# Ordering of PSUM reads between ScalarE and VectorE, handover of the split gate weights, and repacking of the projection weights with fewer SP waits in a two-layer encoder

A Trainium2 kernel in raw Bass, reviewed for correctness before it was run.

## The reference

~~~python
import math
import jax, jax.numpy as jnp
from jax import lax
import numpy as np
D_MODEL = 1024
BATCH = 1
SEQ = 256
DEPTH = 2
GRID_W = 64
HEAD_DIM = 64
ATTN_HEADS = 8
ATTN_KV_HEADS = 2
ATTN_WIDTH = ATTN_HEADS * HEAD_DIM
KV_WIDTH = ATTN_KV_HEADS * HEAD_DIM
HY_HEADS = 4
HY_WIDTH = HY_HEADS * HEAD_DIM
HY_ORDER = 2
FN_GROUPS = 4
FN_WIDTH = FN_GROUPS * HEAD_DIM
D_MIX = ATTN_WIDTH + HY_WIDTH + FN_WIDTH
HY_PROJ = (HY_ORDER + 1) * HY_WIDTH
IN_COLS = ATTN_WIDTH + 2 * KV_WIDTH + HY_PROJ + FN_WIDTH
Q_BLOCK = 128
ROPE_THETA = 10000.0
SHORT_CONV = 3
HY_BANDS = 8
HY_POS_FEATS = 1 + 2 * HY_BANDS
HY_FILTER_WIDTH = 64
HY_FILTERS = HY_ORDER * 2 * HY_WIDTH
HY_FAST_DECAY_PCT = 0.3
HY_SLOW_DECAY_PCT = 1.5
HY_DECAY_TARGET = 1e-2
PEER_KEYS = 128
PEER_EXPERTS = PEER_KEYS * PEER_KEYS
PEER_HEADS = 8
PEER_DK = 256
PEER_TOPK = 16
PEER_TOKEN_BLOCK = 128
EPS = 1e-6
kernel_name = 'hybrid_attn_hyena_fnet_peer_encoder'
def rmsnorm(x, g):
    xf = x.astype(jnp.float32)
    y = xf * lax.rsqrt(jnp.mean(xf * xf, axis=-1, keepdims=True) + EPS)
    return (y * g.astype(jnp.float32)).astype(x.dtype)
def axial_rope_tables(L):
    rows_n = L // GRID_W
    row = jnp.repeat(jnp.arange(rows_n), GRID_W).astype(jnp.float32)
    col = jnp.tile(jnp.arange(GRID_W), rows_n).astype(jnp.float32)
    n_freq = HEAD_DIM // 4
    inv = ROPE_THETA ** (-jnp.arange(n_freq, dtype=jnp.float32) / n_freq)
    ang = jnp.stack([row[:, None] * inv, col[:, None] * inv], axis=1)
    return jnp.cos(ang), jnp.sin(ang)
def apply_axial_rope(x, cos, sin):
    B, L, H, _ = x.shape
    xr = x.astype(jnp.float32).reshape(B, L, H, 2, 2, HEAD_DIM // 4)
    c = cos[None, :, None]
    s = sin[None, :, None]
    x1, x2 = xr[..., 0, :], xr[..., 1, :]
    out = jnp.stack([x1 * c - x2 * s, x2 * c + x1 * s], axis=-2)
    return out.reshape(B, L, H, HEAD_DIM).astype(x.dtype)
def attention_group(q, k, v, q_g, k_g, cos, sin):
    B, L, _ = q.shape
    rep = ATTN_HEADS // ATTN_KV_HEADS
    q = apply_axial_rope(rmsnorm(q.reshape(B, L, ATTN_HEADS, HEAD_DIM), q_g), cos, sin)
    k = apply_axial_rope(rmsnorm(k.reshape(B, L, ATTN_KV_HEADS, HEAD_DIM), k_g), cos, sin)
    v = v.reshape(B, L, ATTN_KV_HEADS, HEAD_DIM)
    n_blk = L // Q_BLOCK
    qb = q.reshape(B, n_blk, Q_BLOCK, ATTN_KV_HEADS, rep, HEAD_DIM).transpose(1, 0, 2, 3, 4, 5)
    scale = HEAD_DIM ** -0.5
    def block(qi):
        s = jnp.einsum('bqgrd,bkgd->bgrqk', qi, k).astype(jnp.float32) * scale
        p = jax.nn.softmax(s, axis=-1).astype(v.dtype)
        return jnp.einsum('bgrqk,bkgd->bqgrd', p, v)
    out = lax.map(block, qb)
    return out.transpose(1, 0, 2, 3, 4, 5).reshape(B, L, ATTN_WIDTH)
def short_conv(u, w, b):
    L = u.shape[1]
    pad = SHORT_CONV // 2
    up = jnp.pad(u, ((0, 0), (pad, pad), (0, 0)))
    y = b
    for j in range(SHORT_CONV):
        y = y + up[:, j:j + L] * w[j]
    return y
def hyena_filter_spectra(L, w1, b1, f1, w2, b2, f2, w3):
    t = jnp.linspace(0.0, 1.0, L, dtype=jnp.float32)[:, None]
    bands = jnp.arange(1, HY_BANDS + 1, dtype=jnp.float32)
    ang = 2.0 * math.pi * t * bands
    z = jnp.concatenate([t, jnp.sin(ang), jnp.cos(ang)], axis=-1)
    h = jnp.sin(f1 * (z @ w1.astype(jnp.float32) + b1))
    h = jnp.sin(f2 * (h @ w2.astype(jnp.float32) + b2))
    h = (h @ w3.astype(jnp.float32)).reshape(L, HY_ORDER, 2, HY_WIDTH)
    rates = jnp.linspace(-math.log(HY_DECAY_TARGET) / HY_SLOW_DECAY_PCT,
                         -math.log(HY_DECAY_TARGET) / HY_FAST_DECAY_PCT, HY_WIDTH, dtype=jnp.float32)
    h = h * jnp.exp(-t[:, :, None, None] * rates)
    h = h * lax.rsqrt(jnp.sum(h * h, axis=(0, 2), keepdims=True) + EPS)
    fwd, bwd = h[:, :, 0], h[:, :, 1]
    k_full = jnp.concatenate([fwd, jnp.zeros_like(fwd[:1]), bwd[1:][::-1]], axis=0)
    return jnp.fft.rfft(k_full, n=2 * L, axis=0)
def long_conv(u, kf, bias):
    L = u.shape[1]
    uf = jnp.fft.rfft(u, n=2 * L, axis=1)
    y = jnp.fft.irfft(uf * kf[None], n=2 * L, axis=1)[:, :L]
    return y + u * bias
def hyena_group(proj, conv_w, conv_b, kf, bias):
    u = short_conv(proj, conv_w, conv_b).astype(jnp.float32)
    v, x1, x2 = jnp.split(u, HY_ORDER + 1, axis=-1)
    z = v
    for n, gate in enumerate((x1, x2)):
        z = gate * long_conv(z, kf[:, n], bias[n].astype(jnp.float32))
    return z
def fourier_group(u, w, b):
    B, L, _ = u.shape
    ug = u.astype(jnp.float32).reshape(B, L, FN_GROUPS, HEAD_DIM)
    f = jnp.fft.fft2(ug, axes=(1, 3), norm='ortho').real
    y = jnp.einsum('blgd,gde->blge', f, w.astype(jnp.float32)).reshape(B, L, FN_WIDTH)
    return y + b.astype(jnp.float32)
def peer(x, w_query, sub_keys, u_tab, v_tab):
    B, L, D = x.shape
    T = B * L
    xt = x.reshape(T, D)
    q = (xt @ w_query).reshape(T, PEER_HEADS, 2, PEER_DK // 2)
    s = jnp.einsum('thpd,phkd->thpk', q, sub_keys).astype(jnp.float32)
    s_top, i_top = lax.top_k(s, PEER_TOPK)
    cand = (s_top[:, :, 0, :, None] + s_top[:, :, 1, None, :]).reshape(T, PEER_HEADS, PEER_TOPK * PEER_TOPK)
    cand_idx = (i_top[:, :, 0, :, None] * PEER_KEYS + i_top[:, :, 1, None, :]).reshape(T, PEER_HEADS, PEER_TOPK * PEER_TOPK)
    best, pos = lax.top_k(cand, PEER_TOPK)
    idx = jnp.take_along_axis(cand_idx, pos, axis=-1)
    g = jax.nn.softmax(best, axis=-1)
    n_blk = T // PEER_TOKEN_BLOCK
    def block(args):
        xb, ib, gb = args
        ue = jnp.take(u_tab, ib, axis=0)
        a = jax.nn.gelu(jnp.einsum('thkd,td->thk', ue, xb).astype(jnp.float32), approximate=False)
        ve = jnp.take(v_tab, ib, axis=0)
        return jnp.einsum('thk,thkd->td', (gb * a).astype(ve.dtype), ve)
    out = lax.map(block, (xt.reshape(n_blk, PEER_TOKEN_BLOCK, D),
                          idx.reshape(n_blk, PEER_TOKEN_BLOCK, PEER_HEADS, PEER_TOPK),
                          g.reshape(n_blk, PEER_TOKEN_BLOCK, PEER_HEADS, PEER_TOPK)))
    return out.reshape(B, L, D).astype(x.dtype)
def setup_inputs(seed: int = 0) -> dict:
    key = jax.random.key(seed)
    ks = jax.random.split(key, 32)
    def nrm(k, shape, scale):
        return jax.random.normal(k, shape, jnp.float32) * scale
    def gain(k, shape):
        return 1.0 + 0.02 * jax.random.normal(k, shape, jnp.float32)
    return {
        'x': nrm(ks[0], (BATCH, SEQ, D_MODEL), 1.0),
        'norm1_g': gain(ks[1], (DEPTH, D_MODEL)),
        'w_in': nrm(ks[2], (DEPTH, D_MODEL, IN_COLS), D_MODEL ** -0.5),
        'q_norm_g': gain(ks[3], (DEPTH, HEAD_DIM)),
        'k_norm_g': gain(ks[4], (DEPTH, HEAD_DIM)),
        'hy_conv_w': nrm(ks[5], (DEPTH, SHORT_CONV, HY_PROJ), SHORT_CONV ** -0.5),
        'hy_conv_b': nrm(ks[6], (DEPTH, HY_PROJ), 0.02),
        'hy_w1': nrm(ks[7], (DEPTH, HY_POS_FEATS, HY_FILTER_WIDTH), HY_POS_FEATS ** -0.5),
        'hy_b1': nrm(ks[8], (DEPTH, HY_FILTER_WIDTH), 0.02),
        'hy_freq1': gain(ks[9], (DEPTH, HY_FILTER_WIDTH)),
        'hy_w2': nrm(ks[10], (DEPTH, HY_FILTER_WIDTH, HY_FILTER_WIDTH), HY_FILTER_WIDTH ** -0.5),
        'hy_b2': nrm(ks[11], (DEPTH, HY_FILTER_WIDTH), 0.02),
        'hy_freq2': gain(ks[12], (DEPTH, HY_FILTER_WIDTH)),
        'hy_w3': nrm(ks[13], (DEPTH, HY_FILTER_WIDTH, HY_FILTERS), HY_FILTER_WIDTH ** -0.5),
        'hy_bias': nrm(ks[14], (DEPTH, HY_ORDER, HY_WIDTH), 0.1),
        'fn_w': nrm(ks[15], (DEPTH, FN_GROUPS, HEAD_DIM, HEAD_DIM), HEAD_DIM ** -0.5),
        'fn_b': nrm(ks[16], (DEPTH, FN_WIDTH), 0.02),
        'mix_norm_g': gain(ks[17], (DEPTH, D_MIX)),
        'w_out': nrm(ks[18], (DEPTH, D_MIX, D_MODEL), D_MIX ** -0.5),
        'norm2_g': gain(ks[19], (DEPTH, D_MODEL)),
        'peer_w_query': nrm(ks[20], (DEPTH, D_MODEL, PEER_HEADS * PEER_DK), D_MODEL ** -0.5),
        'peer_sub_keys': nrm(ks[21], (DEPTH, 2, PEER_HEADS, PEER_KEYS, PEER_DK // 2), (PEER_DK // 2) ** -0.5),
        'peer_u': nrm(ks[22], (DEPTH, PEER_EXPERTS, D_MODEL), D_MODEL ** -0.5),
        'peer_v': nrm(ks[23], (DEPTH, PEER_EXPERTS, D_MODEL), PEER_HEADS ** -0.5),
        'final_g': gain(ks[24], (D_MODEL,)),
    }
def reference(x, norm1_g, w_in, q_norm_g, k_norm_g, hy_conv_w, hy_conv_b, hy_w1, hy_b1, hy_freq1,
              hy_w2, hy_b2, hy_freq2, hy_w3, hy_bias, fn_w, fn_b, mix_norm_g, w_out, norm2_g,
              peer_w_query, peer_sub_keys, peer_u, peer_v, final_g):
    L = x.shape[1]
    cos, sin = axial_rope_tables(L)
    o_k = ATTN_WIDTH
    o_v = o_k + KV_WIDTH
    o_h = o_v + KV_WIDTH
    o_f = o_h + HY_PROJ
    for l in range(DEPTH):
        h = rmsnorm(x, norm1_g[l])
        p = h @ w_in[l]
        a = attention_group(p[..., :o_k], p[..., o_k:o_v], p[..., o_v:o_h],
                            q_norm_g[l], k_norm_g[l], cos, sin)
        kf = hyena_filter_spectra(L, hy_w1[l], hy_b1[l], hy_freq1[l], hy_w2[l], hy_b2[l],
                                  hy_freq2[l], hy_w3[l])
        y = hyena_group(p[..., o_h:o_f], hy_conv_w[l], hy_conv_b[l], kf, hy_bias[l])
        f = fourier_group(p[..., o_f:], fn_w[l], fn_b[l])
        g = mix_norm_g[l]
        mixed = jnp.concatenate([
            rmsnorm(a, g[:ATTN_WIDTH]),
            rmsnorm(y.astype(x.dtype), g[ATTN_WIDTH:ATTN_WIDTH + HY_WIDTH]),
            rmsnorm(f.astype(x.dtype), g[ATTN_WIDTH + HY_WIDTH:]),
        ], axis=-1)
        x = x + mixed @ w_out[l]
        x = x + peer(rmsnorm(x, norm2_g[l]), peer_w_query[l], peer_sub_keys[l], peer_u[l], peer_v[l])
    return rmsnorm(x, final_g)
_drawn_inputs = setup_inputs
def setup_inputs(seed=0):
    import zlib
    import numpy as np
    out = dict(_drawn_inputs(seed))
    spreads = {}
    factors = {'hy_freq2': 2.676, 'final_g': 2.815}
    for name, (base, spread) in spreads.items():
        noise = np.random.default_rng([zlib.crc32(name.encode()), seed]).standard_normal(out[name].shape)
        drawn = base * np.exp(spread * noise) if base else spread * noise
        out[name] = __import__('jax').numpy.asarray(drawn.astype(out[name].dtype))
    for name, factor in factors.items():
        out[name] = (out[name] * factor).astype(out[name].dtype)
    return out
~~~

## The kernel before

This version failed with a data race:

~~~text
PsumBankConflict: PSUM bank conflict (core 0): DVE READ(ps) and the earlier Activation READ(ps) both use PSUM bank 4, partitions 0-31, and nothing orders them: the earlier instruction is Activation instruction #8 and engine DVE is only synchronized with Activation instructions through #7. Two engines may not access one 2048-byte PSUM bank within the same 32-partition quadrant at the same time, reads included and whether or not their bytes overlap (here partitions 0-127 on Activation and 0-127 on DVE): the bank is one single-ported RAM per partition and the hardware does not arbitrate. On trn2 the NEFF runs to completion and NRT reports TRAINIUM_NC_ERROR_TYPE_PSUM_COLLISION (NRT_EXEC_COMPLETED_WITH_ERR, code 1004), a colliding read can return corrupted data and a colliding Activation or DVE write is mostly dropped; measured for every pairing of a PE write, an Activation read or write and a DVE read or write in one block, clean across quadrants and across banks. Order the two with a semaphore wait, or put them on different banks. (neuron-cc's scheduler fences such pairs, in a pass concourse does not run; Tile serializes the accesses to each PSUM bank.)
Prior Instruction I-3627 : ACT Activation out=[dt.float32r@x_hi_set+256:[[2048, 128], [1, 256]]] in=[dt.float32@ps_set+2304:[[4096, 128], [1, 256]], 0, dt.float32@pv_set+1:[[58, 128], [1, 1]], 0] func=ActivationFunctionType.Copy  update:S[h_hi]++1
[cut]
~~~

Parts that the change does not touch are left out, as marked.

~~~python
from contextlib import ExitStack
import concourse.bass as bass
from concourse import mybir
ALU = mybir.AluOpType
ACT = mybir.ActivationFunctionType
AX = mybir.AxisListType
F32 = mybir.dt.float32
F32R = mybir.dt.float32r
U32 = mybir.dt.uint32
P = 128
DEPTH = 2
SEQ = 256
D = 1024
TB = SEQ // P
DT = D // P
HEAD = 64
HEADS, KV_HEADS = 8, 2
A_W, KV_W, HY_W, FN_W = 512, 128, 256, 256
QKV = A_W + 2 * KV_W
CT = (3 * HY_W + FN_W) // P
IN_COLS = QKV + CT * P
PH, KEYS, TOPK = 8, 128, 16
HP = 2 * PH
PICKS = PH * TOPK
EPS = 1e-6
NEG = -3.0e38
INV_2PI = 0.15915494309189535
ROUND = 12582912.0
TWO_PI = (6.28125, 0.0019350051879882812, 3.019916050561733e-07)
SIN_MAX = 3.1415925
PV = {"g1": 0, "g2": 8, "gm": 16, "cw": 24, "cb": 42, "hb": 48, "fb": 52, "b1": 54, "f1": 55, "b2": 56, "f2": 57}
PV_N = 58
PM = {"w1": 0, "w2": 64, "w3": 128, "fw": 1152}
PM_N = 1408
KC = {"ident": 0, "iota": 128, "ones": 256, "cos": 384, "sin": 512, "neg_half": 640, "not_first": 641, "iota16": 642}
KC_N = 658
CF = {"z": 0, "decay": 256, "sin0": 768, "cosn": 1280, "bc": 1536, "bs": 1664}
CF_N = 1792
CD = {"cos": 0, "sin": 512, "icos": 1024, "isin": 1536, "fc": 2048, "fs": 2560}
CD_N = 3072
FILTER_C, FILTER_M = 0, 1792
DFT, GAIN_QK = 3200, 6272
LOADED_AHEAD = 6912
SINE, FILT, FILT_SQ, F_SUM, F_DIF, F_RN = 6912, 7936, 9984, 12032, 13056, 14080
PROBS, PROBS_T, MIXED_SQ = 6912, 9984, 0
TAPS = 9984
SPEC = 14592
ROPE_TAB = 17152
XN = 19712
P_QKV, P_T, FN_U = 21760, 23296, 24844
CONV, Z_T, ROPE, QN = 25356, 26892, 27404, 28684
Q_T, K_T, FN_P = 29964, 30988, 31500
QUERY_T = 0
SUBKEYS = SPEC
CAND, EQ, SCORES = 24576, 26624, 28672
GUARD = 96
A0, B0, O0, Q0, U0, V0, TILES = 0, 8, 16, 24, 40, 168, 296
OUT_ORDER = (6, 7, 4, 5, 0, 1, 2, 3)
EARLY = 40
LO_POOL = 2 * (O0 + 8) + 2 * EARLY
LO_DVE = 2 * TILES - LO_POOL
DVE_STEPS = 51
class Signal:
    def __init__(self, sem, per_layer):
        self.sem, self.per_layer = sem, per_layer
def at(signal, layer, count):
    return signal.sem, layer * signal.per_layer + count
def hybrid_encoder(nc, x_in, w_in, w_out, w_query, sub_keys, tab_u, tab_v, pvec, pmat, gain_qk, kconst, cfilter,
                   cdft, final_g, out):
    with ExitStack() as ctx:
        def sb(name, shape, dt=F32):
            return ctx.enter_context(nc.sbuf_tensor(name, shape, dt))
        def sig(name, per_layer):
            return Signal(ctx.enter_context(nc.semaphore(name)), per_layer)
        work = sb("work", [P, P, SEQ])
        x = sb("x", [P, TB, D])
        x_hi = sb("x_hi", [P, DT, SEQ], F32R)
        x_lo = sb("x_lo", [P, DT, SEQ], F32R)
        raw = sb("raw", [P, 4, D])
        tab_hi = sb("tab_hi", [P, 2, D], F32R)
        tab_lo = sb("tab_lo", [P, 2, D], F32R)
        w_hi = sb("w_hi", [P, 2, SEQ], F32R)
        w_lo = sb("w_lo", [P, 2, SEQ], F32R)
# ... lines 84 to 89 left out
        ps = ctx.enter_context(nc.psum_tensor("ps", [P, 8, 512], F32))
# ... lines 91 to 271 left out
                return lo_pool, 2 * n + h + 1
            return lo_dve, 2 * (n - Q0) + h + 1
        LO_U = 2 * (U0 - Q0 - EARLY)
        LO_V = 2 * (V0 - Q0 - EARLY)
        LO_E = 2 * Q0
        @block.sync
        def _(sp):
            def load_params(layer):
                sp.dma_start(pv[:, :], pvec[layer, :, :]).then_inc(params_in.sem, 16)
                sp.dma_start(fc, cfilter[:, :]).then_inc(params_in.sem, 16)
                sp.dma_start(fm[:, 0:704], pmat[layer, :, 0:704]).then_inc(params_in.sem, 16)
                sp.dma_start(fm[:, 704:1408], pmat[layer, :, 704:1408]).then_inc(params_in.sem, 16)
                sp.dma_start(dft, cdft[:, :]).then_inc(dft_in.sem, 16)
                sp.dma_start(gqk, gain_qk[layer, :, :]).then_inc(gqk_in.sem, 16)
            def load_channels(layer, k):
                sp.dma_start(raw[:, k % 4, :], w_in[layer, k * P:(k + 1) * P, QKV:IN_COLS])\
                  .then_inc(raw_in[k % 4].sem, 16)
            sp.dma_start(x[:, :, :], x_in.rearrange("(b p) d -> p b d", p=P)).then_inc(x_landed.sem, 16)
            sp.dma_start(kc[:, :], kconst[:, :]).then_inc(const_in.sem, 16)
            load_params(0)
            for k in range(4):
                load_channels(0, k)
            with sp.Fori(0, DEPTH) as l:
                def slot_free(n):
                    sp.wait_ge(*at(hi_done, l, 2 * (n - 3)))
                    signal, count = lo_count(n - 4, 1)
                    sp.wait_ge(*at(signal, l, count))
                for k in range(4, DT):
                    slot_free(A0 + k)
                    load_channels(l, k)
                for k in range(DT):
                    slot_free(B0 + k)
                    sp.dma_start(raw[:, k % 4, 0:QKV], w_in[l, k * P:(k + 1) * P, 0:QKV]).then_inc(raw_in[k % 4].sem, 16)
                for n, c in enumerate(OUT_ORDER):
                    slot_free(O0 + n)
                    sp.dma_start(raw[:, n % 4, :], w_out[l, c * P:(c + 1) * P, :]).then_inc(raw_in[n % 4].sem, 16)
                for n in range(16):
                    slot_free(Q0 + n)
                    if n == 4:
                        sp.wait_ge(*at(hyena_done, l, 2))
                        sp.dma_start(subk, sub_keys[l, :, :]).then_inc(subk_in.sem, 16)
                    k, c = n // 2, n % 2
                    sp.dma_start(raw[:, n % 4, :], w_query[l, k * P:(k + 1) * P, c * D:(c + 1) * D])\
                      .then_inc(raw_in[n % 4].sem, 16)
                for n in range(4):
                    slot_free(U0 + n)
                    sp.dma_start(raw[:, n, :], tab_u[l, n, :, :]).then_inc(raw_in[n].sem, 16)
                def stream(i, table, start, signal, offset):
                    for s in range(4):
                        j = i * 4 + s
                        sp.wait_ge(*at(hi_done, l, j * 2 + 2 * start - 6))
                        sp.wait_ge(*at(signal, l, j * 2 + offset - 6))
                        sp.dma_start(raw[:, s, :], table[l, j, :, :]).then_inc(raw_in[s].sem, 16)
                with sp.Fori(1, EARLY // 4 + 1) as i:
                    stream(i, tab_u, U0, lo_pool, LO_E)
                with sp.Fori(EARLY // 4 + 1, 32) as i:
                    stream(i, tab_u, U0, lo_dve, LO_U)
                with sp.Fori(0, 12) as i:
                    stream(i, tab_v, V0, lo_dve, LO_V)
                following = (l + 1) % DEPTH
                sp.wait_ge(*at(whi_done, l, LOADED_AHEAD // SEQ + 1))
                sp.wait_ge(*at(wlo_done, l, LOADED_AHEAD // SEQ + 1))
                load_params(following)
                with sp.Fori(12, 32) as i:
                    stream(i, tab_v, V0, lo_dve, LO_V)
                for k in range(4):
                    sp.wait_ge(*at(hi_done, l, 2 * (TILES + k - 3)))
                    sp.wait_ge(*at(lo_dve, l, LO_DVE + 2 * (k - 3)))
                    load_channels(following, k)
            sp.wait_ge(layer_done.sem, DEPTH + 1)
            sp.dma_start(area(8192, D), final_g[:, :]).then_inc(fg_in.sem, 16)
            sp.wait_ge(fin.sem, 1)
            sp.dma_start(out.rearrange("(b p) d -> p b d", p=P), xn).then_inc(out_written.sem, 16)
            sp.wait_ge(out_written.sem, 16)
        @block.tensor
        def _(pe):
            mm, tr = nc.tensor.matmul, nc.tensor.transpose
            pe.wait_ge(const_in.sem, 16)
            with pe.Fori(0, DEPTH) as l:
                def in_halves(n, h):
                    pe.wait_ge(*at(hi_done, l, 2 * n + h + 1))
                    signal, count = lo_count(n, h)
                    pe.wait_ge(*at(signal, l, count))
                pe.wait_ge(layer_done.sem, l + 1)
                pe.wait_ge(*at(params_in, l, 64))
                mm(ps[0:64, 0, 0:256], fm[0:17, PM["w1"]:PM["w1"] + 64], fc[0:17, CF["z"]:CF["z"] + 256],
                   start=True, stop=True).then_inc(mlp_ready.sem, 1)
                def transpose_x(done):
                    pe.wait_ge(*at(xn_done, l, done))
                    for k in range(DT):
                        for b in range(TB):
# ... lines 363 to 366 left out
                def channels(k):
                    for h in range(2):
                        in_halves(A0 + k, h)
                        for c in range(4 * h, 4 * h + 4):
# ... lines 371 to 376 left out
                            last = mm(bank, lo, x_hi[:, k, :], start=False, stop=(k == DT - 1), skip_group_check=True)
                        last.then_inc(half_used.sem, 1)
                transpose_x(2)
                pe.wait_ge(*at(h_hi, l, 8))
                pe.wait_ge(*at(h_lo, l, 8))
                pe.wait_ge(*at(sine_arg, l, 1))
# ... lines 383 to 423 left out
                for k in range(DT):
                    for h in range(2):
                        in_halves(B0 + k, h)
                        hi, lo = half(tab_hi, B0 + k, h, 384), half(tab_lo, B0 + k, h, 384)
                        for b in range(TB):
# ... lines 429 to 432 left out
                            last = mm(bank, x_lo[:, k, tok], hi, start=False, stop=(k == DT - 1))
                        last.then_inc(half_used.sem, 1)
                def hyena_forward(o):
                    if o == 0:
# ... lines 437 to 472 left out
                last.then_inc(fn2_ready.sem, 1)
                pe.wait_ge(*at(qkv_done, l, 4))
                pe.wait_ge(*at(qk_sq, l, 4))
                pe.wait_ge(*at(rope_done, l, 1))
# ... lines 477 to 589 left out
                pe.wait_ge(*at(scores_dve, l, 2))
                def u_product(i, first, signal, offset):
                    for s in range(4):
                        j = i * 4 + s
# ... lines 594 to 596 left out
                        for h in range(2):
                            pe.wait_ge(*at(hi_done, l, j * 2 + 2 * U0 + h + 1))
                            pe.wait_ge(*at(signal, l, j * 2 + offset + h + 1))
                            for k in range(4):
                                col = slice(k * P, (k + 1) * P)
# ... lines 602 to 604 left out
                                last = mm(bank, lo, x_hi[:, 4 * h + k, :], start=False, stop=(h + k == 4))
                            last.then_inc(half_used.sem, 1)
                u_product(0, True, lo_pool, LO_E)
                with pe.Fori(1, EARLY // 4) as i:
# ... lines 609 to 617 left out
                def gates(i, first):
                    for s in range(2):
# ... lines 620 to 622 left out
                        if not first:
                            pe.wait_ge(*at(weighted, l, n - 1))
                        for t in range(4):
                            last = mm(ps[:, 2 + s, t * P:(t + 1) * P], onehot[:, s, 0, t, :], onehot[:, s, 1, t, :],
# ... lines 627 to 632 left out
                def v_product(i, first, final):
                    for s in range(4):
                        j = i * 4 + s
                        pe.wait_ge(*at(whi_done, l, j + 1))
                        pe.wait_ge(*at(wlo_done, l, j + 1))
                        for h in range(2):
                            pe.wait_ge(*at(hi_done, l, j * 2 + 2 * V0 + h + 1))
                            pe.wait_ge(*at(lo_dve, l, j * 2 + LO_V + h + 1))
                            hi, lo = half(tab_hi, s, h), half(tab_lo, s, h)
                            for b in range(TB):
# ... lines 643 to 647 left out
                                last = mm(bank, w_lo[:, s % 2, tok], hi, start=False, stop=(final and s == 3),
                                          skip_group_check=True)
                            last.then_inc(half_used.sem, 1)
                v_product(0, True, False)
                with pe.Fori(1, 31) as i:
# ... lines 653 to 655 left out
        def _(act):
            fn = nc.scalar.activation
            act.wait_ge(x_landed.sem, 16)
            with act.Fori(0, DEPTH) as l:
                def upper(n, h, width=512):
                    if n >= 2:
                        act.wait_ge(*at(half_used, l, 2 * n + h - 3))
                    if h == 0:
                        act.wait_ge(*at(raw_in[n % 4], l, 16 * (n // 4 + 1)))
                    fn(half(tab_hi, n, h, width), half(raw, n, h, width), ACT.Copy).then_inc(hi_done.sem, 1)
                def square_sums():
                    for b in range(TB):
                        fn(x_lo[:, b * 4:(b + 1) * 4, :], x[:, b, :].rearrange("p (k t) -> p k t", k=4), ACT.Square,
                           accum_out=ss[:, b:b + 1]).then_inc(sq_sum.sem, 1)
                def transposed_upper(gain, ready):
                    for k in range(DT):
                        if k % 2 == 0:
                            act.wait_ge(*at(xT_ready, l, ready + k // 2 + 1))
                        fn(x_hi[:, k, :], ps[:, 4 + k // 2, (k % 2) * 256:(k % 2) * 256 + 256], ACT.Copy,
                           scale=par(gain, k)).then_inc(h_hi.sem, 1)
                act.wait_ge(layer_done.sem, l + 1)
                square_sums()
# ... lines 678 to 692 left out
                act.wait_ge(*at(filt_done, l, 2))
                fn(filt_sq, filt, ACT.Square).then_inc(filt_sq_done.sem, 1)
                upper(5, 0)
                upper(5, 1)
# ... lines 697 to 702 left out
                for n in (8, 9):
                    upper(n, 0, 384)
                    upper(n, 1, 384)
                act.wait_ge(*at(half_used, l, 2 * (A0 + DT)))
                for g in range(3):
                    fn(p_t[:, 2 * g:2 * g + 2, 1:257], ps[:, g, :].rearrange("p (k t) -> p k t", k=2),
                       ACT.Copy).then_inc(chan_done.sem, 1)
                fn(fn_u, ps[:, 3, :].rearrange("p (k t) -> p k t", k=2), ACT.Copy).then_inc(chan_done.sem, 1)
                act.wait_ge(*at(pad_done, l, 1))
                act.wait_ge(*at(chan_done, l, 3))
                act.wait_ge(*at(spec_ready, l, 5))
                for c in range(6):
                    fn(conv[:, c, :], p_t[:, c, 0:256], ACT.Identity, scale=par("cw", c), bias=par("cb", c))
                    fn(tap1[:, c, :], p_t[:, c, 1:257], ACT.Copy, scale=par("cw", 6 + c))
                    last = fn(tap2[:, c, :], p_t[:, c, 2:258], ACT.Copy, scale=par("cw", 12 + c))
                    if c == 5:
                        last.then_inc(conv_taps.sem, 1)
                    upper(10 + c, 0, 384)
                    upper(10 + c, 1, 384)
                act.wait_ge(*at(half_used, l, 2 * (B0 + DT)))
                for n, cols in enumerate((384, 256, 384, 256)):
                    start = (n // 2) * 640 + (n % 2) * 384
                    fn(rope[:, start:start + cols], ps[:, 4 + n, 0:cols], ACT.Square).then_inc(qk_sq.sem, 1)
                def z_transposed(o):
                    act.wait_ge(*at(zT_ready, l, o + 1))
                    fn(z_t, ps[:, 0, :].rearrange("p (b c) -> p b c", b=TB), ACT.Copy).then_inc(zT_done.sem, 1)
                def exponentials(u):
                    act.wait_ge(*at(max_done, l, u + 1))
                    g = u % 2
                    for s in range(4):
                        last = fn(probs[:, g, s, :],
                                  ps[:, 4 + 2 * g + s // 2, (s % 2) * 256:(s % 2) * 256 + 256], ACT.Exp,
                                  bias=nmx[:, 4 * g + s:4 * g + s + 1], scale=HEAD ** -0.5,
                                  accum_out=rs[:, 4 * g + s:4 * g + s + 1])
                    last.then_inc(exp_done.sem, 1)
                def probs_transposed(u):
                    act.wait_ge(*at(pT_ready, l, u + 1))
                    fn(probs_t[:, u, 0, :, :], ps[:, 4 + 2 * (u % 2), :].rearrange("p (s q) -> p s q", q=P),
                       ACT.Copy).then_inc(pT_act.sem, 1)
                def attention_out(b):
                    act.wait_ge(*at(attn_ready, l, 2 * b + 2))
                    fn(mixed_sq[:, 0:4, b * P:(b + 1) * P], ps[:, 3, :].rearrange("p (k q) -> p k q", k=4),
                       ACT.Square).then_inc(attn_sq.sem, 1)
                    for k in range(4):
                        last = fn(x_hi[:, k, b * P:(b + 1) * P], ps[:, 3, k * P:(k + 1) * P], ACT.Copy,
# ... lines 748 to 752 left out
                for b in range(TB):
                    act.wait_ge(*at(fn1_ready, l, b + 1))
                    fn(fn_p[:, b, :, :, :], ps[:, (3, 0)[b], :].rearrange("p (q m c) -> p q m c", q=2, m=2),
                       ACT.Copy).then_inc(fn1_done.sem, 1)
                act.wait_ge(*at(fn2_ready, l, 1))
                for q in range(2):
                    last = fn(fn_u[:, q, :], ps[:, 3, q * 256:(q + 1) * 256], ACT.Identity, bias=par("fb", q))
                last.then_inc(fn2_done.sem, 1)
                for g in range(3):
                    dst = (q_t[:, 0:2, :], q_t[:, 2:4, :], k_t)[g]
                    act.wait_ge(*at(qkT_ready, l, g + 1))
                    fn(dst, ps[:, 4 + g, :].rearrange("p (k t) -> p k t", k=2), ACT.Copy).then_inc(qkT_done.sem, 1)
                act.wait_ge(*at(fn2_done, l, 1))
                for q in range(2):
# ... lines 767 to 780 left out
                last.then_inc(mix_hi.sem, 1)
                fn(mixed_sq[:, 4:6, :], conv[:, 0:2, :], ACT.Square).then_inc(hyena_sq.sem, 1)
                probs_transposed(2)
                probs_transposed(3)
# ... lines 785 to 789 left out
                upper(Q0, 1)
                act.wait_ge(*at(half_used, l, 2 * Q0))
                for b in range(TB):
                    act.wait_ge(*at(out_added, l, 4 + b + 1))
# ... lines 794 to 802 left out
                upper(U0, 1)
                act.wait_ge(*at(half_used, l, 2 * U0))
                for g in range(4):
                    fn(query_t[:, 2 * g:2 * g + 2, :], ps[:, g, :].rearrange("p (k t) -> p k t", k=2),
                       ACT.Copy).then_inc(query_act.sem, 1)
                upper(U0 + 1, 0)
                upper(U0 + 1, 1)
                for g in range(4):
                    act.wait_ge(*at(scores_ready, l, 4 + g + 1))
                    fn(scores[:, 1, 4 * g:4 * g + 4, :], ps[:, 4 + g, :].rearrange("p (k n) -> p k n", k=4),
                       ACT.Copy).then_inc(scores_act.sem, 1)
                def u_upper(i, s):
                    for h in range(2):
                        act.wait_ge(*at(half_used, l, i * 8 + 2 * (U0 + s) + h - 3))
                        if h == 0:
                            act.wait_ge(*at(raw_in[s], l, i * 16 + 16 * (U0 // 4 + 1)))
                        fn(half(tab_hi, s, h), half(raw, s, h), ACT.Copy).then_inc(hi_done.sem, 1)
                def gelu(n, bank):
                    act.wait_ge(*at(half_used, l, n * 4 + 2 * U0 + 4))
                    fn(work[:, bass.ds(2 * n, 2), :], ps[:, bank, :].rearrange("p (k t) -> p k t", k=2),
                       ACT.Gelu).then_inc(gelu_done.sem, 1)
# ... lines 824 to 835 left out
                act.wait_ge(*at(best_done, l, 1))
                fn(best.rearrange("p b h n -> p (b h n)"), best.rearrange("p b h n -> p (b h n)"),
                   ACT.Exp).then_inc(gate_exp.sem, 1)
                with act.Fori(8, GUARD // 4) as i:
                    u_quad(i)
                act.wait_ge(*at(topk_done, l, 1))
                with act.Fori(GUARD // 4, 32) as i:
                    u_quad(i)
                gelu(63, 1)
                def v_quad(i):
                    for s in range(4):
                        for h in range(2):
                            act.wait_ge(*at(half_used, l, i * 8 + 2 * (V0 + s) + h - 3))
                            if h == 0:
                                act.wait_ge(*at(raw_in[s], l, i * 16 + 16 * (V0 // 4 + 1)))
                            fn(half(tab_hi, s, h), half(raw, s, h), ACT.Copy).then_inc(hi_done.sem, 1)
                            if h == 0:
                                act.wait_ge(*at(weighted, l, 64))
                                fn(w_hi[:, s % 2, :], work[:, i * 4 + s, :], ACT.Copy).then_inc(whi_done.sem, 1)
                with act.Fori(0, 32) as i:
                    v_quad(i)
            act.wait_ge(layer_done.sem, DEPTH + 1)
            for b in range(TB):
                fn(x_lo[:, b * 4:(b + 1) * 4, :], x[:, b, :].rearrange("p (k t) -> p k t", k=4), ACT.Square,
                   accum_out=ss[:, b:b + 1]).then_inc(sq_sum.sem, 1)
        @block.gpsimd
        def _(pool):
            tt = nc.gpsimd.tensor_tensor
            pool.wait_ge(const_in.sem, 16)
            with pool.Fori(0, DEPTH) as l:
                def inverse_root(n, dst, src, width):
                    pool.wait_ge(*at(mean_sq, l, n))
                    tt(dst, src, neg_half.broadcast_to([P, width]), ALU.pow).then_inc(inv_root.sem, 1)
                def lower(n, h, width=512):
                    if n >= 2:
                        pool.wait_ge(*at(half_used, l, 2 * n + h - 3))
                    pool.wait_ge(*at(hi_done, l, 2 * n + h + 1))
                    tt(half(tab_lo, n, h, width), half(raw, n, h, width), half(tab_hi, n, h, width).bitcast(F32),
                       ALU.subtract).then_inc(lo_pool.sem, 1)
                pool.wait_ge(layer_done.sem, l + 1)
                inverse_root(1, rinv, ms, 2)
# ... lines 877 to 915 left out
                def u_lower(i):
                    for s in range(4):
                        for h in range(2):
                            pool.wait_ge(*at(half_used, l, i * 8 + 2 * (U0 + s) + h - 3))
                            pool.wait_ge(*at(hi_done, l, i * 8 + 2 * (U0 + s) + h + 1))
                            tt(half(tab_lo, s, h), half(raw, s, h), half(tab_hi, s, h).bitcast(F32),
                               ALU.subtract).then_inc(lo_pool.sem, 1)
                with pool.Fori(0, EARLY // 4) as i:
                    u_lower(i)
# ... lines 925 to 931 left out
                with pool.Fori(0, 32) as i:
                    scale_hot(i)
            pool.wait_ge(mean_sq.sem, DEPTH * 4 + 1)
            tt(rinv, ms, neg_half.broadcast_to([P, 2]), ALU.pow).then_inc(inv_root.sem, 1)
        @block.vector
        def _(dve):
# ... lines 938 to 941 left out
            with dve.Fori(0, DEPTH) as l:
                count = [0]
                def link(ins):
                    count[0] += 1
                    ins.then_inc(dve_step.sem, 1)
                    dve.wait_ge(*at(dve_step, l, count[0]))
                def norm_scale(n):
                    dve.wait_ge(*at(sq_sum, l, 2 * n + 2))
                    v.tensor_scalar(ms, ss, 1.0 / D, EPS, ALU.mult, ALU.add).then_inc(mean_sq.sem, 1)
                    dve.wait_ge(*at(inv_root, l, (1, 4)[n]))
                    for b in range(TB):
                        v.tensor_scalar(xn[:, b, :], x[:, b, :], rinv[:, b:b + 1], None, ALU.mult)\
                            .then_inc(xn_done.sem, 1)
                def transposed_lower(gain, done):
                    for k in range(DT):
                        dve.wait_ge(*at(h_hi, l, done + k + 1))
                        v.scalar_tensor_tensor(x_lo[:, k, :], ps[:, 4 + k // 2, (k % 2) * 256:(k % 2) * 256 + 256],
                                               par(gain, k), x_hi[:, k, :].bitcast(F32), ALU.mult, ALU.subtract)\
                            .then_inc(h_lo.sem, 1)
                def sine_argument(n, bank):
                    dve.wait_ge(*at(mlp_ready, l, n + 1))
                    link(v.tensor_scalar(arg, ps[0:64, bank, 0:256], par(("b1", "b2")[n], rows=64),
                                         par(("f1", "f2")[n], rows=64), ALU.add, ALU.mult))
                    link(v.tensor_scalar(turns, arg, INV_2PI, ROUND, ALU.mult, ALU.add))
                    link(v.tensor_scalar(turns, turns, ROUND, None, ALU.subtract))
                    for part in TWO_PI:
                        link(v.scalar_tensor_tensor(arg, turns, -part, arg, ALU.mult, ALU.add))
                    v.tensor_scalar(arg, arg, SIN_MAX, -SIN_MAX, ALU.min, ALU.max).then_inc(sine_arg.sem, 1)
                norm_scale(0)
                dve.wait_ge(*at(params_in, l, 64))
                sine_argument(0, 0)
# ... lines 973 to 999 left out
                v.tensor_copy(fn_m.rearrange("p m q c -> p (m q c)"), ps[:, 5, :]).then_inc(fn_m_done.sem, 1)
                dve.wait_ge(*at(half_used, l, 2 * (B0 + DT)))
                for n in range(4):
                    v.tensor_copy(p_qkv[:, n // 2, (n % 2) * 384:(n % 2) * 384 + 384], ps[:, 4 + n, 0:384])\
                        .then_inc(qkv_done.sem, 1)
                dve.wait_ge(*at(qk_sq, l, 4))
                rope3 = rope.rearrange("p (b n) -> p b n", b=TB)
                qn3 = qn.rearrange("p (b n) -> p b n", b=TB)
                link(v.tensor_reduce(ss20, rope.rearrange("p (n d) -> p n d", d=HEAD), AX.X, ALU.add))
                v.tensor_scalar(ms20, ss20, 1.0 / HEAD, EPS, ALU.mult, ALU.add).then_inc(mean_sq.sem, 1)
                dve.wait_ge(*at(qkv_done, l, 4))
                dve.wait_ge(*at(inv_root, l, 2))
                for b in range(TB):
# ... lines 1013 to 1101 left out
                for n, g in enumerate((2, 1, 0)):
                    dve.wait_ge(*at(half_used, l, 2 * (O0 + (2, 4, 8)[n])))
                    for b in range(TB):
                        bank = (4 if g == 1 else 0) + 2 * b
# ... lines 1106 to 1111 left out
                def lower(n, h):
                    dve.wait_ge(*at(half_used, l, 2 * n + h - 3))
                    dve.wait_ge(*at(hi_done, l, 2 * n + h + 1))
                    v.tensor_tensor(half(tab_lo, n, h), half(raw, n, h), half(tab_hi, n, h).bitcast(F32),
                                    ALU.subtract).then_inc(lo_dve.sem, 1)
                for n in range(Q0, U0):
                    lower(n, 0)
                    lower(n, 1)
                dve.wait_ge(*at(half_used, l, 2 * U0))
                for g in range(4):
                    v.tensor_copy(query_t[:, 8 + 2 * g:10 + 2 * g, :],
# ... lines 1123 to 1173 left out
                def u_lower(i):
                    for s in range(4):
                        for h in range(2):
                            dve.wait_ge(*at(half_used, l, i * 8 + 2 * (U0 + s) + h - 3))
                            dve.wait_ge(*at(hi_done, l, i * 8 + 2 * (U0 + s) + h + 1))
                            v.tensor_tensor(half(tab_lo, s, h), half(raw, s, h), half(tab_hi, s, h).bitcast(F32),
                                            ALU.subtract).then_inc(lo_dve.sem, 1)
                settled(dve)
                with dve.Fori(EARLY // 4, 32) as i:
# ... lines 1183 to 1187 left out
                dve.wait_ge(*at(gelu_done, l, 64))
                def hot(i, s, side, signal, early):
                    n = i * 2 + s
                    if not early:
                        dve.wait_ge(*at(gates_ready, l, n - 1))
                    v.tensor_tensor(onehot[:, s, side, :, :],
                                    iota.rearrange("p (a c) -> p a c", a=1).broadcast_to([P, 4, P]),
                                    picks[:, side, bass.ds(n * 4, 4)].rearrange("p (t a) -> p t a", a=1)
                                    .broadcast_to([P, 4, P]), ALU.is_equal).then_inc(signal.sem, 1)
                def weigh(n, s):
                    dve.wait_ge(*at(gates_ready, l, n + 1))
                    cell = work[:, :, bass.ds(n * 4, 4)]
                    v.tensor_tensor(cell, ps[:, 2 + s, :].rearrange("p (t j) -> p j t", t=4), cell, ALU.mult)\
                        .then_inc(weighted.sem, 1)
                def gate_body(i, first):
                    hot(i, 0, 0, hot_i, first)
# ... lines 1204 to 1206 left out
                    hot(i, 1, 0, hot_i, first)
                    hot(i, 1, 1, hot_j, first)
                    weigh(i * 2, 0)
                gate_body(0, True)
                with dve.Fori(1, 32) as i:
                    gate_body(i, False)
                weigh(63, 1)
                settled(dve)
                with dve.Fori(0, 32) as i:
                    for s in range(4):
                        for h in range(2):
                            dve.wait_ge(*at(half_used, l, i * 8 + 2 * (V0 + s) + h - 3))
                            dve.wait_ge(*at(hi_done, l, i * 8 + 2 * (V0 + s) + h + 1))
                            v.tensor_tensor(half(tab_lo, s, h), half(raw, s, h), half(tab_hi, s, h).bitcast(F32),
                                            ALU.subtract).then_inc(lo_dve.sem, 1)
                            if h == 0:
                                dve.wait_ge(*at(whi_done, l, i * 4 + s + 1))
                                v.tensor_tensor(w_lo[:, s % 2, :], work[:, i * 4 + s, :],
                                                w_hi[:, s % 2, :].bitcast(F32), ALU.subtract).then_inc(wlo_done.sem, 1)
                dve.wait_ge(*at(half_used, l, 2 * TILES))
                v.tensor_tensor(x[:, :, :].rearrange("p b d -> p (b d)"), ps[:, 4:8, :].rearrange("p k n -> p (k n)"),
                                x[:, :, :].rearrange("p b d -> p (b d)"), ALU.add).then_inc(layer_done.sem, 1)
                assert count[0] == dve_step.per_layer, f"dve_step counts {count[0]} per layer"
                dve.wait_ge(*at(layer_done, l, 2))
            dve.wait_ge(sq_sum.sem, DEPTH * 4 + 2)
            v.tensor_scalar(ms, ss, 1.0 / D, EPS, ALU.mult, ALU.add).then_inc(mean_sq.sem, 1)
            dve.wait_ge(inv_root.sem, DEPTH * 4 + 1)
            dve.wait_ge(fg_in.sem, 16)
            for b in range(TB):
                last = v.scalar_tensor_tensor(xn[:, b, :], x[:, b, :], rinv[:, b:b + 1], area(8192, D), ALU.mult,
                                              ALU.mult)
            last.then_inc(fin.sem, 1)
def constants():
# ... lines 1240 to 1246 left out
    col = np.tile(np.arange(64), SEQ // 64).astype(f32)
# ... lines 1248 to 1291 left out
def layouts(i):
# ... lines 1293 to 1295 left out
    pvec = np.zeros((DEPTH, P, PV_N), f32)
    def cols(v, k):
        return v.reshape(DEPTH, k, P).transpose(0, 2, 1)
    pvec[:, :, 0:8] = cols(a["norm1_g"], 8)
# ... lines 1300 to 1304 left out
    pvec[:, :, 52:54] = cols(a["fn_b"], 2)
    for n, name in enumerate(("hy_b1", "hy_freq1", "hy_b2", "hy_freq2")):
        pvec[:, 0:64, 54 + n] = a[name]
    pmat = np.zeros((DEPTH, P, PM_N), f32)
    pmat[:, 0:17, 0:64] = a["hy_w1"]
    pmat[:, 0:64, 64:128] = a["hy_w2"]
    pmat[:, 0:64, 128:1152] = a["hy_w3"]
    for g in range(4):
        q, h = g // 2, g % 2
        pmat[:, h * 64:(h + 1) * 64, 1152 + q * P + h * 64:1152 + q * P + (h + 1) * 64] = a["fn_w"][:, g]
    gqk = np.concatenate([np.tile(a["q_norm_g"], (1, 8)), np.tile(a["k_norm_g"], (1, 2))], axis=1)
    gqk = np.ascontiguousarray(np.broadcast_to(gqk[:, None, :], (DEPTH, P, 640)))
    subk = np.ascontiguousarray(a["peer_sub_keys"].transpose(0, 4, 2, 1, 3).reshape(DEPTH, P, HP * KEYS))
    tu = np.ascontiguousarray(a["peer_u"].reshape(DEPTH, P, P, DT, P).transpose(0, 2, 4, 3, 1).reshape(DEPTH, P, P, D))
    tv = np.ascontiguousarray(a["peer_v"].reshape(DEPTH, P, P, D).transpose(0, 2, 1, 3))
    kc, cf, cd = constants()
    return {
        "x_in": a["x"].reshape(SEQ, D), "w_in": a["w_in"], "w_out": a["w_out"], "w_query": a["peer_w_query"],
        "sub_keys": subk, "tab_u": tu, "tab_v": tv, "pvec": pvec, "pmat": pmat, "gain_qk": gqk, "kconst": kc,
        "cfilter": cf, "cdft": cd,
        "final_g": np.ascontiguousarray(np.broadcast_to(a["final_g"][None, :], (P, D))),
    }
def kernel(**inputs):
    import concourse.bacc as bacc
    from concourse.bass_utils import run_bass_kernel_spmd
    nc = bacc.Bacc("TRN2", target_bir_lowering=False, num_devices=1)
    arrays = layouts(inputs)
    args = [nc.dram_tensor(name, v.shape, mybir.dt.from_np(v.dtype), kind="ExternalInput").ap()
            for name, v in arrays.items()]
    out = nc.dram_tensor("out", (SEQ, D), F32, kind="ExternalOutput").ap()
    hybrid_encoder(nc, *args, out)
    r = run_bass_kernel_spmd(nc, [arrays], core_ids=[0])
    return r.results[0]["out"].reshape(1, SEQ, D)
~~~

## The change

The revision keeps ScalarE and VectorE from reading one PSUM bank at the same time. VectorE now starts on a bank of transposed activations only when ScalarE has finished both of its halves, and the q/k squares are taken from the SBUF copy `p_qkv` instead of from PSUM. The `w_hi`/`w_lo` splits move to the second half of each V tile, where the wait covers the whole earlier use of the slot. The three projection weights are joined into one DRAM tensor `w_proj`, and SP drops the `hi_done` waits that the lower-half signals already imply.

~~~diff
--- before.py
+++ after.py
@@ -64,9 +64,9 @@
     def __init__(self, sem, per_layer):
         self.sem, self.per_layer = sem, per_layer
 def at(signal, layer, count):
     return signal.sem, layer * signal.per_layer + count
-def hybrid_encoder(nc, x_in, w_in, w_out, w_query, sub_keys, tab_u, tab_v, pvec, pmat, gain_qk, kconst, cfilter,
+def hybrid_encoder(nc, x_in, w_proj, sub_keys, tab_u, tab_v, pvec, pmat, gain_qk, kconst, cfilter,
                    cdft, final_g, out):
     with ExitStack() as ctx:
         def sb(name, shape, dt=F32):
             return ctx.enter_context(nc.sbuf_tensor(name, shape, dt))
@@ -283,60 +283,57 @@
                 sp.dma_start(fm[:, 704:1408], pmat[layer, :, 704:1408]).then_inc(params_in.sem, 16)
                 sp.dma_start(dft, cdft[:, :]).then_inc(dft_in.sem, 16)
                 sp.dma_start(gqk, gain_qk[layer, :, :]).then_inc(gqk_in.sem, 16)
             def load_channels(layer, k):
-                sp.dma_start(raw[:, k % 4, :], w_in[layer, k * P:(k + 1) * P, QKV:IN_COLS])\
+                sp.dma_start(raw[:, k % 4, :], w_proj[layer, k * P:(k + 1) * P, 0:D])\
                   .then_inc(raw_in[k % 4].sem, 16)
             sp.dma_start(x[:, :, :], x_in.rearrange("(b p) d -> p b d", p=P)).then_inc(x_landed.sem, 16)
             sp.dma_start(kc[:, :], kconst[:, :]).then_inc(const_in.sem, 16)
             load_params(0)
             for k in range(4):
                 load_channels(0, k)
             with sp.Fori(0, DEPTH) as l:
+                following = (l + 1) % DEPTH
                 def slot_free(n):
-                    sp.wait_ge(*at(hi_done, l, 2 * (n - 3)))
                     signal, count = lo_count(n - 4, 1)
                     sp.wait_ge(*at(signal, l, count))
                 for k in range(4, DT):
                     slot_free(A0 + k)
                     load_channels(l, k)
                 for k in range(DT):
                     slot_free(B0 + k)
-                    sp.dma_start(raw[:, k % 4, 0:QKV], w_in[l, k * P:(k + 1) * P, 0:QKV]).then_inc(raw_in[k % 4].sem, 16)
+                    sp.dma_start(raw[:, k % 4, 0:QKV], w_proj[l, k * P:(k + 1) * P, D:D + QKV]).then_inc(raw_in[k % 4].sem, 16)
                 for n, c in enumerate(OUT_ORDER):
                     slot_free(O0 + n)
-                    sp.dma_start(raw[:, n % 4, :], w_out[l, c * P:(c + 1) * P, :]).then_inc(raw_in[n % 4].sem, 16)
+                    sp.dma_start(raw[:, n % 4, :], w_proj[l, c * P:(c + 1) * P, IN_COLS:IN_COLS + D]).then_inc(raw_in[n % 4].sem, 16)
                 for n in range(16):
                     slot_free(Q0 + n)
                     if n == 4:
                         sp.wait_ge(*at(hyena_done, l, 2))
                         sp.dma_start(subk, sub_keys[l, :, :]).then_inc(subk_in.sem, 16)
                     k, c = n // 2, n % 2
-                    sp.dma_start(raw[:, n % 4, :], w_query[l, k * P:(k + 1) * P, c * D:(c + 1) * D])\
+                    sp.dma_start(raw[:, n % 4, :], w_proj[l, k * P:(k + 1) * P, IN_COLS + (c + 1) * D:IN_COLS + (c + 2) * D])\
                       .then_inc(raw_in[n % 4].sem, 16)
                 for n in range(4):
                     slot_free(U0 + n)
                     sp.dma_start(raw[:, n, :], tab_u[l, n, :, :]).then_inc(raw_in[n].sem, 16)
-                def stream(i, table, start, signal, offset):
+                def stream(i, table, signal, offset):
                     for s in range(4):
                         j = i * 4 + s
-                        sp.wait_ge(*at(hi_done, l, j * 2 + 2 * start - 6))
                         sp.wait_ge(*at(signal, l, j * 2 + offset - 6))
                         sp.dma_start(raw[:, s, :], table[l, j, :, :]).then_inc(raw_in[s].sem, 16)
                 with sp.Fori(1, EARLY // 4 + 1) as i:
-                    stream(i, tab_u, U0, lo_pool, LO_E)
+                    stream(i, tab_u, lo_pool, LO_E)
                 with sp.Fori(EARLY // 4 + 1, 32) as i:
-                    stream(i, tab_u, U0, lo_dve, LO_U)
+                    stream(i, tab_u, lo_dve, LO_U)
                 with sp.Fori(0, 12) as i:
-                    stream(i, tab_v, V0, lo_dve, LO_V)
-                following = (l + 1) % DEPTH
+                    stream(i, tab_v, lo_dve, LO_V)
                 sp.wait_ge(*at(whi_done, l, LOADED_AHEAD // SEQ + 1))
                 sp.wait_ge(*at(wlo_done, l, LOADED_AHEAD // SEQ + 1))
                 load_params(following)
                 with sp.Fori(12, 32) as i:
-                    stream(i, tab_v, V0, lo_dve, LO_V)
+                    stream(i, tab_v, lo_dve, LO_V)
                 for k in range(4):
-                    sp.wait_ge(*at(hi_done, l, 2 * (TILES + k - 3)))
                     sp.wait_ge(*at(lo_dve, l, LO_DVE + 2 * (k - 3)))
                     load_channels(following, k)
             sp.wait_ge(layer_done.sem, DEPTH + 1)
             sp.dma_start(area(8192, D), final_g[:, :]).then_inc(fg_in.sem, 16)
@@ -718,12 +715,13 @@
                     if c == 5:
                         last.then_inc(conv_taps.sem, 1)
                     upper(10 + c, 0, 384)
                     upper(10 + c, 1, 384)
-                act.wait_ge(*at(half_used, l, 2 * (B0 + DT)))
                 for n, cols in enumerate((384, 256, 384, 256)):
                     start = (n // 2) * 640 + (n % 2) * 384
-                    fn(rope[:, start:start + cols], ps[:, 4 + n, 0:cols], ACT.Square).then_inc(qk_sq.sem, 1)
+                    act.wait_ge(*at(qkv_done, l, n + 1))
+                    fn(rope[:, start:start + cols], p_qkv[:, n // 2, (n % 2) * 384:(n % 2) * 384 + cols],
+                       ACT.Square).then_inc(qk_sq.sem, 1)
                 def z_transposed(o):
                     act.wait_ge(*at(zT_ready, l, o + 1))
                     fn(z_t, ps[:, 0, :].rearrange("p (b c) -> p b c", b=TB), ACT.Copy).then_inc(zT_done.sem, 1)
                 def exponentials(u):
@@ -847,12 +845,12 @@
                         for h in range(2):
                             act.wait_ge(*at(half_used, l, i * 8 + 2 * (V0 + s) + h - 3))
                             if h == 0:
                                 act.wait_ge(*at(raw_in[s], l, i * 16 + 16 * (V0 // 4 + 1)))
+                            else:
+                                fn(w_hi[:, s % 2, :], work[:, i * 4 + s, :], ACT.Copy).then_inc(whi_done.sem, 1)
                             fn(half(tab_hi, s, h), half(raw, s, h), ACT.Copy).then_inc(hi_done.sem, 1)
-                            if h == 0:
-                                act.wait_ge(*at(weighted, l, 64))
-                                fn(w_hi[:, s % 2, :], work[:, i * 4 + s, :], ACT.Copy).then_inc(whi_done.sem, 1)
+                act.wait_ge(*at(weighted, l, 64))
                 with act.Fori(0, 32) as i:
                     v_quad(i)
             act.wait_ge(layer_done.sem, DEPTH + 1)
             for b in range(TB):
@@ -953,9 +951,10 @@
                         v.tensor_scalar(xn[:, b, :], x[:, b, :], rinv[:, b:b + 1], None, ALU.mult)\
                             .then_inc(xn_done.sem, 1)
                 def transposed_lower(gain, done):
                     for k in range(DT):
-                        dve.wait_ge(*at(h_hi, l, done + k + 1))
+                        if k % 2 == 0:
+                            dve.wait_ge(*at(h_hi, l, done + k + 2))
                         v.scalar_tensor_tensor(x_lo[:, k, :], ps[:, 4 + k // 2, (k % 2) * 256:(k % 2) * 256 + 256],
                                                par(gain, k), x_hi[:, k, :].bitcast(F32), ALU.mult, ALU.subtract)\
                             .then_inc(h_lo.sem, 1)
                 def sine_argument(n, bank):
@@ -1218,9 +1217,9 @@
                             dve.wait_ge(*at(half_used, l, i * 8 + 2 * (V0 + s) + h - 3))
                             dve.wait_ge(*at(hi_done, l, i * 8 + 2 * (V0 + s) + h + 1))
                             v.tensor_tensor(half(tab_lo, s, h), half(raw, s, h), half(tab_hi, s, h).bitcast(F32),
                                             ALU.subtract).then_inc(lo_dve.sem, 1)
-                            if h == 0:
+                            if h == 1:
                                 dve.wait_ge(*at(whi_done, l, i * 4 + s + 1))
                                 v.tensor_tensor(w_lo[:, s % 2, :], work[:, i * 4 + s, :],
                                                 w_hi[:, s % 2, :].bitcast(F32), ALU.subtract).then_inc(wlo_done.sem, 1)
                 dve.wait_ge(*at(half_used, l, 2 * TILES))
@@ -1316,11 +1315,12 @@
     gqk = np.ascontiguousarray(np.broadcast_to(gqk[:, None, :], (DEPTH, P, 640)))
     subk = np.ascontiguousarray(a["peer_sub_keys"].transpose(0, 4, 2, 1, 3).reshape(DEPTH, P, HP * KEYS))
     tu = np.ascontiguousarray(a["peer_u"].reshape(DEPTH, P, P, DT, P).transpose(0, 2, 4, 3, 1).reshape(DEPTH, P, P, D))
     tv = np.ascontiguousarray(a["peer_v"].reshape(DEPTH, P, P, D).transpose(0, 2, 1, 3))
+    w_proj = np.concatenate([a["w_in"][:, :, QKV:], a["w_in"][:, :, :QKV], a["w_out"], a["peer_w_query"]], axis=2)
     kc, cf, cd = constants()
     return {
-        "x_in": a["x"].reshape(SEQ, D), "w_in": a["w_in"], "w_out": a["w_out"], "w_query": a["peer_w_query"],
+        "x_in": a["x"].reshape(SEQ, D), "w_proj": w_proj,
         "sub_keys": subk, "tab_u": tu, "tab_v": tv, "pvec": pvec, "pmat": pmat, "gain_qk": gqk, "kconst": kc,
         "cfilter": cf, "cdft": cd,
         "final_g": np.ascontiguousarray(np.broadcast_to(a["final_g"][None, :], (P, D))),
     }
~~~

## The check

The check is the build for the chip, then a run in the instruction-level simulator with its race detector on. The run must end, and the outputs must be finite and agree with the reference within bounds. The ways it can end:

A. it passes
B. a data race: two accesses to the same memory (SBUF, PSUM or DRAM) that nothing orders, a PSUM bank conflict among them
C. a semaphore race: a wait that different increments can meet, or an increment or clear that is not ordered with a wait and can change what the wait sees
D. deadlock or hang: instructions wait on each other for ever, whether the build finds the cycle, the simulator stops, or the run times out
E. NaN or inf turns up in an output or on the way
F. wrong values: finite, but they differ from the reference by more than the check allows
G. a read of memory that was never written or still holds another tile's data, or an access out of bounds
H. the build refuses the kernel: no space, an operand or instruction that the hardware rules do not allow, or a check of the builder such as low-precision accumulation
I. the chip stops the program with an error

## The review, before the run

**Reported conflict.** `transposed_upper` reads two 256-column halves of bank `4 + k // 2`. `transposed_lower` used to start after the first half. It now waits at even k for `done + k + 2`. With `done = 0` the targets are 2, 4, 6, 8, so both ScalarE reads of a bank are finished before VectorE reads it. ScalarE meanwhile reads a later bank. ScalarE waits only for `xT_ready` in this loop, so no cycle forms. If `done` is 8 in the second call, the last target is 16, the second group of eight.

**q/k squares.** ScalarE read banks 4–7 while VectorE copied the same banks, which was a second conflict of the same kind. Now each square waits for `qkv_done` n+1 and reads `p_qkv`. VectorE makes all four copies before it waits for `qk_sq` 4, so there is no deadlock. Columns are right: 384 + 256 gives the 640 of q and k for each token block. `p_qkv` (21760–23296) and `rope` (27404–28684) do not overlap. PE still waits for both `qkv_done` 4 and `qk_sq` 4.

**`w_hi`/`w_lo` slots.** The slot is `s % 2`, so tile n reuses that of n−2, which PE reads in both halves. The h=0 wait is `half_used` ≥ 2n−3, which covers only half 0 of n−2. The h=1 wait is 2n−2, which covers half 1 too. Moving both writes to h=1 closes a real overwrite. PE at tile j needs `whi_done` j+1, which needs only PE tile j−2 finished, so it progresses.

On VectorE, `whi_done` precedes the `hi_done` of the same half, so its wait is already met. `act.wait_ge(*at(weighted, l, 64))` stands before the loop. The gates use VectorE, PE and Pool, and the last GELU is issued earlier, so nothing there needs a V-tile `hi_done`.

**Removed `hi_done` waits.** Each `lower` waits for `hi_done` of the same half before it increments `lo_pool` or `lo_dve`. An SP wait on the lower half therefore orders ScalarE's read of `raw` by transitivity. `upper` already relies on the same kind of chain for `tab_hi`.

Counts, with each wait naming half 1 of the tile four earlier:
- Early U: j=43 needs 48+86−6 = 128, the full `LO_POOL`.
- Late U: j=44 needs 88−48−6 = 34, which is 32 for the query tiles plus 2.
- V: j=0 needs 208−6 = 202, which is U tile 124.
- Next-layer prefetch: k=0 needs 464−6 = 458, which is V tile 124.

**Params reload.** 6912/256 + 1 = 28, so rows 0–27 of `work` are consumed before `load_params` overwrites 0–6911. Moving `following` to the top of the loop body leaves its value unchanged.

**`w_proj`.** Columns are 1024 channels, 768 QKV, 1024 output and 2048 query, 4864 in all. The slices 0:D, D:D+QKV, IN_COLS:IN_COLS+D and the two query slices match the concatenation. The last ends at 1792+3·1024 = 4864. The dictionary order matches the new signature.

**Other banks in view.** Exponentials follow `max_done`. Query and score evacuations are split by bank between ScalarE and VectorE. GELU alternates banks 0/1, gates use 2/3 and V uses 4–7. The arithmetic is unchanged, apart from where the squares read.

**Least trusted.** The earlier run stopped at the first activation transpose, so the later phases have no shown result. The attention output in bank 3 deserves the least trust. ScalarE squares it and writes `x_hi` from it, and a VectorE lower part presumably reads the same bank under a signal that is not shown. The `last = fn(...)` form suggests a signal after the whole bank. The hidden filter and Hyena bank reuse is the next risk.

A 0.64, B 0.17, C 0.03, D 0.04, E 0.02, F 0.05, G 0.02, H 0.02, I 0.01

Forecast: A

## The result

The version passed the check.

## Why

**Transposed activations, banks 4–7.** The earlier run decides this place. Its Activation instruction reads `ps_set+2304`, and 2304 = 4·512 + 256, so it is the second half of bank 4. Its output at `x_hi_set+256` and scale at `pv_set+1` give k = 1 of the first `transposed_upper`. VectorE had waited for one `h_hi` increment only, so its k = 0 read could meet ScalarE's k = 1 read.

Now `dve.wait_ge(*at(h_hi, l, done + k + 2))` stands at even k only. With `done` 0 the targets are 2, 4, 6, 8: both ScalarE reads of a bank are finished before VectorE reads it in this loop.

A small slip would be to drop `if k % 2 == 0:`. Then k = 7 asks for 9. In code order VectorE's k = 7 belongs to the first call, while a ninth ScalarE increment could come only after the first eight. PE's `pe.wait_ge(*at(h_lo, l, 8))` needs VectorE's k = 7, so if that ninth increment belongs to the second call, all three stop. Not run.

**q/k squares.** The old code let ScalarE square `ps[:, 4 + n, 0:cols]` while VectorE copied the same banks after the same `half_used` wait. The earlier run stopped before it could show that. Now `act.wait_ge(*at(qkv_done, l, n + 1))` precedes each square and the operand is `p_qkv` in SBUF, so ScalarE no longer reads these banks for the squares. VectorE issues all four copies before `dve.wait_ge(*at(qk_sq, l, 4))`; that wait placed between the copies would have closed a cycle.

**`w_hi` and `w_lo`.** The slot is `s % 2`, so tile n overwrites tile n−2, which PE reads in both halves. The wait `2 * (V0 + s) + h - 3` gives 2n−3 at h = 0, only the first half of n−2, and 2n−2 at h = 1, both halves. Both writes now sit at h = 1. VectorE also reads `w_hi` to form `w_lo`; that read is finished too, because PE waits for `wlo_done` j+1 before using the tile. The old position left PE's second half open; not run on its own.

**The moved `weighted` wait.** ScalarE now waits for 64 before the first V tile. VectorE's V loop and PE's `v_product` both come after the gates in code order, and `gelu(63, 1)` is already issued, so nothing before the gates' end needs a V-tile `hi_done`.

**Dropped `hi_done` waits.** Every lower-half step in the printed code waits for `hi_done` of its own half before it increments, so SP's remaining wait covers ScalarE's read of `raw`. The offsets agree:
- Early U, j = 43: 86 + 48 − 6 = 128, all of `LO_POOL`.
- First V, j = 0: 208 − 6 = 202, U tile 124.
- Prefetch, k = 0: 464 − 6 = 458, V tile 124.

An offset two too small would cover only the tile five earlier, and a load could overwrite a tile still being read. Not run.

**`w_proj`.** The slices follow the order of the concatenation, 1024 + 768 + 1024 + 2048 = 4864 columns, and the last query slice ends there. A wrong order would stay in bounds and most likely give finite wrong values. Not run.

**Not settled.** Only the whole change was run. No run isolates one part, so whether the squares or `w_hi` would have been reported alone is not shown. Bank reuse in the omitted lines is covered only by the pass.

## On a chip

The Trainium skill's "ScalarE: Activation LUTs" puts ScalarE's table error at up to 165 ULP for exp, measured on inputs in [1,2); here the results of Exp and Gelu, and the top-k picks computed from them, depend on such tables. No chip run is shown, so timing and the outcome on hardware are open.

## The review in hindsight

The forecast was right. Two steps decided it. One was working out the `h_hi` targets as 2, 4, 6, 8, which closes the reported conflict without asking for an increment that does not come. The other was noticing that the q/k squares were a second conflict of the same kind which the first report could not show, and that the new SBUF operand removes it.

The counts for the dropped `hi_done` waits (128, 34, 202, 458) and the 2n−3 against 2n−2 argument for `w_hi` also hold.

One small gap: for the `w_hi` slot the review named only PE as the earlier reader. VectorE reads it as well, in the subtraction that makes `w_lo`. PE's `pe.wait_ge(*at(wlo_done, l, j + 1))` closes that, and it should have been quoted. The place trusted least, bank 3 in the attention output, rests partly on omitted lines, and the pass showed no conflict there.

## What to carry to other kernels

A race report may name only the first conflict, so after fixing it look for every other pair of engines that read or write one PSUM bank in the same quadrant; the Trainium skill's "PSUM — Partial Sum Buffer" counts reads against reads as collisions. One way is to make the second engine wait for the first engine's last access to the bank, or to read an SBUF copy after that copy's signal; check as well that the bank's next user waits for both engines. For a double-buffered slot, check that the wait before the write covers the last use by every reader. When dropping a wait as implied, name the remaining signal that carries it and check its count with numbers.
